# A change to a kernel

A Trainium2 kernel in Tile. Each change is traced through the code before it is run; then its result is given, and at the end why.

## The inputs

From the reference program:

~~~python
D_MODEL = 1024
BATCH = 1
SEQ = 2048
DEPTH = 1
CONV_CH = 512
CONV_WIDTH = 31
N_HEADS = 8
N_KV_HEADS = 2
HEAD_DIM = 64
WINDOW = 128
ATTN_BLOCK = 128
N_GROUPS = 4
EXPERTS_PER_GROUP = 8
N_EXPERTS = N_GROUPS * EXPERTS_PER_GROUP
EXPERT_TOP_K = 2
D_FF_EXPERT = 512
MOE_BLOCK = 128
NORM_EPS = 1e-6
Q_DIM = N_HEADS * HEAD_DIM
KV_DIM = N_KV_HEADS * HEAD_DIM
IN_COLS = 2 * CONV_CH + Q_DIM + 2 * KV_DIM + 2 * D_MODEL
kernel_name = "hybrid_conv_swa_sink_alibi_hiermoe"
_drawn_inputs = setup_inputs
def setup_inputs(seed: int = 0) -> dict:
    key = jax.random.key(seed)
    ks = jax.random.split(key, 24)
    f32 = jnp.float32
    def nrm(k, shape, scale):
        return jax.random.normal(k, shape, f32) * scale
    L = DEPTH
    return {
        "x": jax.random.normal(ks[0], (BATCH, SEQ, D_MODEL), f32),
        "g_mix": 1.0 + nrm(ks[1], (L, D_MODEL), 0.02),
        "w_in": nrm(ks[2], (L, D_MODEL, IN_COLS), D_MODEL ** -0.5),
        "w_dw": nrm(ks[3], (L, CONV_WIDTH, 1, CONV_CH), CONV_WIDTH ** -0.5),
        "b_dw": nrm(ks[4], (L, CONV_CH), 0.02),
        "ln_conv_g": 1.0 + nrm(ks[5], (L, CONV_CH), 0.02),
        "ln_conv_b": nrm(ks[6], (L, CONV_CH), 0.02),
        "sinks": nrm(ks[7], (L, N_HEADS), 0.5),
        "w_conv_out": nrm(ks[8], (L, CONV_CH, D_MODEL), CONV_CH ** -0.5),
        "w_attn_out": nrm(ks[9], (L, Q_DIM, D_MODEL), Q_DIM ** -0.5),
        "w_out": nrm(ks[10], (L, D_MODEL, D_MODEL), D_MODEL ** -0.5),
        "g_ffn": 1.0 + nrm(ks[11], (L, D_MODEL), 0.02),
        "w_group": nrm(ks[12], (L, D_MODEL, N_GROUPS), D_MODEL ** -0.5),
        "b_group": nrm(ks[13], (L, N_GROUPS), 0.01),
        "w_expert": nrm(ks[14], (L, D_MODEL, N_EXPERTS), D_MODEL ** -0.5),
        "b_expert": nrm(ks[15], (L, N_EXPERTS), 0.01),
        "w_gate": nrm(ks[16], (L, N_EXPERTS, D_MODEL, D_FF_EXPERT), D_MODEL ** -0.5),
        "w_up": nrm(ks[17], (L, N_EXPERTS, D_MODEL, D_FF_EXPERT), D_MODEL ** -0.5),
        "w_down": nrm(ks[18], (L, N_EXPERTS, D_FF_EXPERT, D_MODEL), D_FF_EXPERT ** -0.5),
        "g_final": 1.0 + nrm(ks[19], (D_MODEL,), 0.02),
    }
def setup_inputs(seed=0):
    import zlib
    import numpy as np
    out = dict(_drawn_inputs(seed))
    spreads = {}
    factors = {'g_mix': 3.146,
     'ln_conv_g': 10.199,
     'ln_conv_b': 11.262,
     'sinks': 37.742,
     'b_group': 24.378,
     'b_expert': 18.337,
     'g_final': 8.059,
     'b_dw': 6.489,
     'g_ffn': 4.526}
    for name, (base, spread) in spreads.items():
        noise = np.random.default_rng([zlib.crc32(name.encode()), seed]).standard_normal(out[name].shape)
        drawn = base * np.exp(spread * noise) if base else spread * noise
        out[name] = __import__('jax').numpy.asarray(drawn.astype(out[name].dtype))
    for name, factor in factors.items():
        out[name] = (out[name] * factor).astype(out[name].dtype)
    return out
~~~

## The kernel

This version passes the check below. Parts that the changes do not touch are left out, as marked.

~~~python
from contextlib import ExitStack
import concourse.bass as bass
import concourse.tile as tile
from concourse import mybir
from concourse._compat import with_exitstack
from concourse.masks import make_identity
F32 = mybir.dt.float32
F32R = mybir.dt.float32r
BF16 = mybir.dt.bfloat16
I32 = mybir.dt.int32
AF = mybir.ActivationFunctionType
OP = mybir.AluOpType
AX = mybir.AxisListType
ENG = mybir.EngineType
PSUM = bass.MemoryType.PSUM
T, D = 2048, 1024
CC, CW = 512, 31
NH, HD, WIN = 8, 64, 128
NG, EG, NE = 4, 8, 32
FF = 512
# ... lines 21 to 26 stand in the diff
NBMAX = T // 128
KD = D // 128
BIG = 1.0e30
def _f(ap):
    return ap.bitcast(F32)
def rsqrt(nc, pool, x, shape, scale, tag):
    V = nc.vector
    v = pool.tile(shape, F32, name=tag + "v")
    V.tensor_scalar(v, x, scale, EPS, op0=OP.mult, op1=OP.add)
    r = pool.tile(shape, F32, name=tag + "r")
    nc.scalar.activation(r, v, AF.Sqrt)
    V.reciprocal(r, r)
    V.tensor_tensor(v, v, r, OP.mult)
    V.tensor_tensor(v, v, r, OP.mult)
    V.tensor_scalar(v, v, -0.5, 1.5, op0=OP.mult, op1=OP.add)
    V.tensor_tensor(r, r, v, OP.mult)
    return r
class Dense:
    def __init__(self, tc, ctx, con, a, d):
        self.tc, self.nc, self.con, self.a, self.d = tc, tc.nc, con, a, d
        ec = ctx.enter_context
        self.xn = ec(tc.tile_pool(name="xn", bufs=1))
        self.gm = ec(tc.tile_pool(name="gm", bufs=24))
        self.raw = ec(tc.tile_pool(name="draw", bufs=3))
        self.whi = ec(tc.tile_pool(name="dwhi", bufs=3))
        self.wlo = ec(tc.tile_pool(name="dwlo", bufs=3))
        self.wk = ec(tc.tile_pool(name="dwk", bufs=1))
        self.sm = ec(tc.tile_pool(name="dsm", bufs=2))
        self.ps = ec(tc.tile_pool(name="dps", bufs=1, space=PSUM))
        wk = self.wk
        self.hist = wk.tile([128, 4, CW - 1], F32, name="hist")
        self.nc.vector.memset(self.hist, 0.0)
        self.khi, self.klo, self.vhi, self.vlo = [
            wk.tile([128, 128 + TC], F32R, name=n) for n in ("khi", "klo", "vhi", "vlo")]
        self.xhi, self.xlo = [self.xn.tile([128, KD, TC], F32R, name=n) for n in ("xhi", "xlo")]
        self.qhi, self.qlo = [wk.tile([128, 4, TC], F32R, name=n) for n in ("qhi", "qlo")]
    def unit(self, dt=F32):
        return self.gm.tile([128, CW - 1 + TC], dt, name="gm")
    def scratch(self):
        return self.wk.tile([128, TC], F32, name="sg", bufs=3)
    def mm(self):
        return self.ps.tile([128, 512], F32, name="mm", bufs=4)
    def tp(self):
        return self.ps.tile([128, 512], F32, name="tp", bufs=2)
# ... lines 71 to 87 stand in the diff
            (wh, wl), (xh, xl) = ws[k], xs[k]
            for i, (w, x) in enumerate(((wh, xh), (wh, xl), (wl, xh))):
# ... lines 90 to 136 stand in the diff
                next(self.bg[0])
# ... lines 138 to 172 stand in the diff
        self.acc.append(a)
        nc.vector.tensor_scalar(a, v[:, 0:TC], con.cw[:, t, 0:1], con.cw[:, t, CW:CW + 1], op0=OP.mult, op1=OP.add)
        yield
# ... lines 176 to 193 stand in the diff
        nc.scalar.activation(t2, rs, AF.Square)
# ... lines 195 to 317 stand in the diff
            nc.sync.dma_start(self.d.h[rows, :], hs[i])
            sq = self.scratch().bitcast(BF16)
            nc.scalar.activation(sq, hs[i], AF.Square, accum_out=ss[:, i:i + 1])
        rs = self.rstd(ss, NT, D)
        for i in range(NT):
# ... lines 323 to 350 stand in the diff
        def t(name, *s, dt=F32):
            return sm.tile([128, NT] + list(s), dt, name=name, bufs=1)
        def bc(ap, n):
            return ap.unsqueeze(2).to_broadcast([128, NT, n])
        def io(ap, n):
            return ap[:, 0:n].unsqueeze(1).to_broadcast([128, NT, n])
        def argmax(x, n, tag):
            mx = t(tag + "m")
            V.tensor_reduce(mx, x, AX.X, OP.max)
            eq = t(tag + "q", n)
            V.tensor_tensor(eq, x, bc(mx, n), OP.is_equal)
            V.tensor_tensor(eq, eq, io(con.iom, n), OP.mult)
            ix = t(tag + "i")
            V.tensor_reduce(ix, eq, AX.X, OP.min)
# ... lines 365 to 367 left out
        gl = L[:, :, 0:NG]
# ... lines 369 to 371 left out
        nc.scalar.activation(gs, gs, AF.Exp)
        pg = t("pg")
        V.tensor_reduce(pg, gs, AX.X, OP.add)
        V.reciprocal(pg, pg)
        em = t("em", NG, EG)
        el = L[:, :, NG:].rearrange("p i (g e) -> p i g e", e=EG)
        for i in range(NT):
            V.tensor_tensor(em[:, i], el[:, i], goh[:, i, :].unsqueeze(2).to_broadcast([128, NG, EG]), OP.mult)
        ei = t("ei", EG)
        V.tensor_reduce(ei, em.rearrange("p i g e -> p i e g"), AX.X, OP.add)
        m1, i1, o1 = argmax(ei, EG, "a")
        e2 = t("e2", EG)
        V.scalar_tensor_tensor(e2, o1, -BIG, ei, op0=OP.mult, op1=OP.add)
        m2, i2, _ = argmax(e2, EG, "b")
        ex = t("ex")
        V.tensor_tensor(ex, m2, m1, OP.subtract)
        nc.scalar.activation(ex, ex, AF.Exp)
        r = t("r")
        V.tensor_scalar(r, ex, 1.0, None, op0=OP.add)
        V.reciprocal(r, r)
        V.tensor_tensor(r, r, pg, OP.mult)
# ... lines 393 to 395 left out
        V.tensor_tensor(w[:, :, 1, 1], r, ex, OP.mult)
        nc.gpsimd.iota(ent[:, :, :, 0], pattern=[[128, NT], [0, 2]], base=c * TC, channel_multiplier=1)
        eid = t("eid", 2)
        gb = t("gb")
        V.tensor_scalar(gb, gix, float(EG), float(32 * EG + 32), op0=OP.mult, op1=OP.add)
        V.tensor_tensor(eid[:, :, 0], gb, i1, OP.add)
        V.tensor_tensor(eid[:, :, 1], gb, i2, OP.add)
        oh = t("oh", 2, NE)
        for k in range(2):
            V.tensor_tensor(oh[:, :, k, :], con.io32k.unsqueeze(1).to_broadcast([128, NT, NE]), bc(eid[:, :, k], NE),
                            OP.is_equal)
        A = t("A", NE, dt=BF16)
        V.tensor_tensor(A, oh[:, :, 0, :], oh[:, :, 1, :], OP.add)
        pp = self.tp()
        for i in range(NT):
# ... lines 411 to 414 left out
        o = pp[:, NT * NE:(NT + 1) * NE]
        for i in range(NT):
            nc.tensor.matmul(o, con.one, A[:, i, :], start=i == 0, stop=i == NT - 1)
        pos = t("pos", NE)
        V.tensor_tensor(pos, pp[:, 0:NT * NE].rearrange("p (i e) -> p i e", e=NE),
                        con.run.unsqueeze(1).to_broadcast([128, NT, NE]), OP.add)
        V.tensor_tensor(con.run, con.run, o, OP.add)
        for k in range(2):
            V.tensor_tensor(oh[:, :, k, :], oh[:, :, k, :], pos, OP.mult)
        sp = t("sp", 2)
        V.tensor_reduce(sp, oh, AX.X, OP.add)
# ... lines 426 to 429 left out
        V.tensor_copy(sh, si)
        rw = t("rw", 2)
        V.tensor_scalar(rw, eid, float(NBMAX), None, op0=OP.mult)
        V.scalar_tensor_tensor(rw, sp, float(NE * NBMAX), rw, op0=OP.mult, op1=OP.add)
        V.scalar_tensor_tensor(rw, sh, float(1 - 128 * NE * NBMAX), rw, op0=OP.mult, op1=OP.add)
        ri = t("ri", 2, dt=I32)
        V.tensor_copy(ri, rw)
        for i in range(NT):
            for k in range(2):
                st = nc.gpsimd.indirect_dma_start(
                    out=self.d.slots, out_offset=bass.IndirectOffsetOnAxis(ap=ri[:, i, k:k + 1], axis=0),
                    in_=ent[:, i, k, :], in_offset=None)
                for o in self.d.scat:
# ... lines 443 to 470 stand in the diff
        self.order = dict((i, i) for i in range(FIXED))
        ec = ctx.enter_context
        self.raw = ec(tc.tile_pool(name="raw", bufs=RAW, reuse_waits="tile"))
        self.w = ec(tc.tile_pool(name="w", bufs=WBUF, reuse_waits="tile"))
        wk = self.wk = ec(tc.tile_pool(name="mwk", bufs=1, reuse_waits="tile"))
        self.ps = ec(tc.tile_pool(name="mps", bufs=1, space=PSUM))
        self.W, self.sl, self.code = {}, {}, {}
    def setup(self):
        wk = self.wk
        self.h = wk.tile([128, FF], F32, name="h")
        self.pidx = wk.tile([128, 1], I32, name="pidx")
        self.xb = wk.tile([128, D], F32, name="xb")
        self.xe = wk.tile([128, D], F32, name="xe")
        for t in (self.xb, self.xe):
            self.nc.gpsimd.memset(t, 0.0)
    def split(self, hi, lo, src):
        self.nc.scalar.copy(hi, src)
        self.nc.vector.tensor_sub(lo, src, _f(hi))
# ... lines 489 to 491 left out
    def fetch(self, i, cs):
        out = []
        for c in cs if i < NE else ():
            r = self.raw.tile([128, 1024], F32, name="r")
            if c < KD:
                src = self.of((self.a.w_gate, self.a.w_up)[c % 2], i).rearrange("(k p) c -> p k c", p=128)
                self.nc.sync.dma_start(r.rearrange("p (k c) -> p k c", c=FF), src[:, c // 2 * 2:c // 2 * 2 + 2, :])
            else:
                src = self.of(self.a.w_down, i)
                self.nc.sync.dma_start(r, src[(c - KD) * 128:(c - KD + 1) * 128, :])
            w = self.w.tile([128, 2, 1024], F32R, name="w")
            self.W.setdefault(i, {})[c] = (w[:, 0, :], w[:, 1, :])
            out.append((w, r))
        return out
    def halve(self, ws):
        for w, r in ws:
            self.split(w[:, 0, :], w[:, 1, :], r)
    def load(self, i, cs):
        self.halve(self.fetch(i, cs))
    def load_slots(self, i):
        if i >= NE:
            return
        t = self.wk.tile([128, NBMAX, 2], I32, name="sl", bufs=4)
# ... lines 515 to 528 left out
    def px(self, base):
        return self.ps.tile([128, 512], F32, name="pxb" if base else "pxe", bufs=2)
    def pend_h(self, base):
        nc = self.nc
        ph = self.px(base)
        for f in range(4):
            nc.tensor.transpose(ph[:, f * 128:(f + 1) * 128], self.h[:, f * 128:(f + 1) * 128], self.con.ident)
        hi = self.wk.tile([128, 512], F32R, name="hThi")
        lo = self.wk.tile([128, 512], F32R, name="hTlo")
        self.split(hi, lo, ph)
        return hi, lo
    def down(self, W, hT):
        nc = self.nc
        py = [self.ps.tile([128, 512], F32, name=f"py{s}", bufs=1) for s in range(2)]
        for f in range(4):
            fs = slice(f * 128, (f + 1) * 128)
            whi, wlo = W[KD + f]
            for i, (h, w) in enumerate(((hT[0], whi), (hT[0], wlo), (hT[1], whi))):
# ... lines 547 to 557 left out
    def block(self, e, col, xg, pend, rest=(), mid=None, after=None, base=False):
        nc, con = self.nc, self.con
        tag = "b" if base else "e"
        xhi = self.wk.tile([128, D], F32R, name="xh" + tag)
        xlo = self.wk.tile([128, D], F32R, name="xl" + tag)
        def tx(s):
            pt = self.px(base)
# ... lines 565 to 567 left out
            ss = slice(s * 512, (s + 1) * 512)
            self.split(xhi[:, ss], xlo[:, ss], pt)
        pg = self.ps.tile([128, FF], F32, name="pg", bufs=1)
        pu = self.ps.tile([128, FF], F32, name="pu", bufs=1)
        def gate_up(k0, k1):
            W = self.W[e]
            for x, part in ((xhi, 0), (xhi, 1), (xlo, 0)):
                for k in range(k0, k1):
                    st, sp = k == 0 and x is xhi and part == 0, k == KD - 1 and x is xlo
# ... lines 577 to 590 left out
        py = self.down(pend, hT) if pend is not None else None
# ... lines 592 to 600 left out
    def run(self):
        tc, nc = self.tc, self.nc
        self.load_slots(0)
        self.load_slots(1)
        self.gather(self.col(0, 0)[0], self.xb)
        for e in range(NE):
            v = self.code[e]
            more = v > NE + NE - 1
            for case in tc.Switch({ENG.Pool: more}, 2):
                if case == 1:
                    self.gather(self.col(e, 1)[0], self.xe)
            nxt = []
            def early():
                self.load_slots(e + 2)
                if e + 1 < NE:
                    self.gather(self.col(e + 1, 0)[0], self.xb)
            def after():
                nxt.extend(self.fetch(e + 1, range(AHEAD)))
                for case in tc.Switch({ENG.Activation: more, ENG.DVE: more}, 2):
                    if case == 0:
                        self.halve(nxt)
            self.block(e, self.col(e, 0), self.xb, self.W.get(e - 1), range(AHEAD, 12),
                       early, after, True)
            self.W.pop(e - 1, None)
            self.extra(e, 1, v, nxt)
        self.scatter(self.down(self.W[NE - 1], self.pend_h(True)))
    def extra(self, e, b, v, nxt):
        tc = self.tc
        with tc.If(v > b * NE + NE - 1):
            if b < 4:
                def mid():
# ... lines 632 to 641 left out
def expert_order(tc, pool, con, pt):
# ... lines 643 to 646 left out
    V.scalar_tensor_tensor(kr, con.run, big, con.io32k, op0=OP.mult, op1=OP.add)
# ... lines 648 to 655 left out
    last = float(NE - FIXED - 1)
# ... lines 657 to 666 left out
    V.tensor_scalar(nbf, con.run, 127.0, None, op0=OP.add)
# ... lines 668 to 678 left out
class NS:
    pass
def constants(tc, ctx, a):
    nc = tc.nc
    con = NS()
    p = ctx.enter_context(tc.tile_pool(name="con", bufs=1))
    con.pool = p
    con.ident = p.tile([128, 128], F32, name="ident")
    make_identity(nc, con.ident)
    con.eps = p.tile([128, 1], F32, name="eps")
    nc.vector.memset(con.eps, EPS)
    con.io32k = p.tile([128, NE], F32, name="io32k")
    nc.gpsimd.iota(con.io32k, pattern=[[1, NE]], base=0, channel_multiplier=0, allow_small_or_imprecise_dtypes=True)
    con.late = p.tile([128, NE], F32, name="late")
    nc.vector.memset(con.late, 1.0)
    nc.vector.memset(con.late[:, 0:FIXED], -1.0)
    con.pid = p.tile([128, 2], F32, name="pid")
    nc.gpsimd.iota(con.pid[:, 0:1], pattern=[[0, 1]], base=0, channel_multiplier=1, allow_small_or_imprecise_dtypes=True)
    nc.vector.tensor_scalar(con.pid[:, 1:2], con.pid[:, 0:1], float(FIXED), None, op0=OP.is_ge)
    con.run = p.tile([128, NE], F32, name="run")
    nc.vector.memset(con.run, 0.0)
    return con
def dense_constants(tc, ctx, con, a, dn):
    nc = tc.nc
    p = ctx.enter_context(tc.tile_pool(name="dcon", bufs=1))
    con.mean = p.tile([128, 128], F32, name="mean")
    nc.vector.memset(con.mean, 1.0 / CC)
    con.one = p.tile([128, 128], BF16, name="one")
    nc.vector.memset(con.one, 1.0)
    con.tri = p.tile([128, 128], BF16, name="tri")
    nc.gpsimd.affine_select(con.tri, con.one, [[1, 128]], OP.is_gt, 0.0, base=0, channel_multiplier=-1)
    con.bias = p.tile([128, NH, 2 * WIN], BF16, name="bias")
    con.iom = p.tile([128, EG], F32, name="iom")
    nc.gpsimd.iota(con.iom, pattern=[[1, EG]], base=-32, channel_multiplier=0, allow_small_or_imprecise_dtypes=True)
    con.sel = p.tile([128, 36], F32, name="sel")
    nc.vector.tensor_copy(con.sel, con.ident[:, 0:36])
    nc.vector.tensor_add(con.sel, con.sel, con.ident[:, 36:72])
    con.gffn = p.tile([128, D], F32, name="gffn")
    nc.scalar.dma_start(con.gffn, a.g_ffn.to_broadcast([128, D]))
    con.sinks = p.tile([128, NH], F32, name="sinks")
    nc.scalar.dma_start(con.sinks, a.sinks.to_broadcast([128, NH]))
    con.br = p.tile([128, 36], F32, name="br")
    nc.scalar.dma_start(con.br[:, 0:NG], a.b_group.to_broadcast([128, NG]))
    nc.scalar.dma_start(con.br[:, NG:], a.b_expert.to_broadcast([128, NE]))
    con.cw = p.tile([128, 4, CW + 3], F32, name="cw")
    con.gmix = p.tile([128, D], F32, name="gmix")
    nc.scalar.dma_start(con.gmix, a.g_mix.to_broadcast([128, D]))
    con.wr = p.tile([128, KD, 128], F32R, name="wr")
    rel = dn.scratch()[:, 0:2 * WIN]
# ... lines 728 to 730 left out
    for h in range(NH):
        nc.vector.tensor_scalar(con.bias[:, h, :], rel, -2.0 ** (-8.0 * (h + 1) / NH), None, op0=OP.mult)
    rows = dn.scratch()[0:CW + 3, :]
    nc.scalar.dma_start(rows[0:CW, :], a.w_dw)
    nc.scalar.dma_start(rows[CW:CW + 1, :], a.b_dw)
    nc.scalar.dma_start(rows[CW + 1:CW + 2, :], a.ln_conv_g)
    nc.scalar.dma_start(rows[CW + 2:CW + 3, :], a.ln_conv_b)
    for t in range(4):
        pc = dn.tp()[:, 0:CW + 3]
        nc.tensor.transpose(pc, rows[:, t * 128:(t + 1) * 128], con.ident[0:CW + 3, 0:CW + 3])
        nc.vector.tensor_copy(con.cw[:, t, :], pc)
    wr = dn.scratch()[:, 0:KD * 36].rearrange("p (k c) -> p k c", c=36)
    nc.scalar.dma_start(wr[:, :, 0:NG], a.w_group.rearrange("(k p) c -> p k c", p=128))
    nc.scalar.dma_start(wr[:, :, NG:], a.w_expert.rearrange("(k p) c -> p k c", p=128))
    z = dn.scratch()[:, 0:KD * 56].rearrange("p (k c) -> p k c", c=56)
    nc.vector.memset(z, 0.0)
    nc.vector.tensor_copy(con.wr[:, :, 72:128], z)
    nc.vector.tensor_copy(con.wr[:, :, 0:36], wr)
    nc.vector.tensor_sub(con.wr[:, :, 36:72], wr, _f(con.wr[:, :, 0:36]))
@with_exitstack
def block_kernel(ctx, tc, x, g_mix, w_in, w_dw, b_dw, ln_conv_g, ln_conv_b, sinks, w_conv_out, w_attn_out, w_out,
                 g_ffn, w_group, b_group, w_expert, b_expert, w_gate, w_up, w_down, g_final, out, dbg=None):
    nc = tc.nc
    a = NS()
    a.x, a.g_mix, a.w_in, a.w_dw = x[0], g_mix, w_in[0], w_dw.rearrange("o w i c -> (o w i) c")
    a.b_dw, a.ln_conv_g, a.ln_conv_b, a.sinks = b_dw, ln_conv_g, ln_conv_b, sinks
    a.w_conv_out, a.w_attn_out, a.w_out = w_conv_out[0], w_attn_out[0], w_out[0]
    a.g_ffn, a.w_group, a.b_group, a.w_expert, a.b_expert = g_ffn, w_group[0], b_group, w_expert[0], b_expert
    a.w_gate, a.w_up, a.w_down = w_gate[0], w_up[0], w_down[0]
    d = NS()
    d.h = nc.dram_tensor("h_scratch", [T + 128, D], F32, kind="Internal").ap()
    d.xn2 = nc.dram_tensor("xn2_scratch", [T, D], F32, kind="Internal").ap()
    d.slots = nc.dram_tensor("slot_scratch", [128 * NE * NBMAX, 2], I32, kind="Internal").ap()
    d.scat = []
    con = constants(tc, ctx, a)
    sv = d.slots.rearrange("(p c) w -> p c w", p=128)
    with tc.tile_pool(name="init", bufs=1) as ip:
        e = ip.tile([128, NE * NBMAX, 2], I32, name="empty")
        nc.vector.memset(e, 0)
        nc.gpsimd.iota(e[:, :, 0], pattern=[[0, NE * NBMAX]], base=T, channel_multiplier=1)
        nc.scalar.dma_start(sv, e)
        z = ip.tile([128, D], F32, name="zero")
        nc.vector.memset(z, 0.0)
        nc.scalar.dma_start(d.h[T:T + 128, :], z)
# ... lines 775 to 781 stand in the diff
        m.load(0, range(AHEAD))
        m.setup()
        m.row = expert_order(tc, mo, con, m.ps.tile([128, 512], F32, name="pxe", bufs=2))
        with tc.manual_schedule(engines={ENG.PE, ENG.Activation, ENG.DVE, ENG.Pool}):
            m.run()
    fp = ctx.enter_context(tc.tile_pool(name="fin", bufs=4))
    fc = ctx.enter_context(tc.tile_pool(name="finc", bufs=1))
    gf = fc.tile([128, D], F32, name="gf")
    nc.scalar.dma_start(gf, g_final.unsqueeze(0).to_broadcast([128, D]))
    for i in range(T // 128):
        rows = slice(i * 128, (i + 1) * 128)
        t = fp.tile([128, D], F32, name="ft")
        nc.sync.dma_start(t, d.h[rows, :])
        sq = fp.tile([128, D], F32, name="fsq", bufs=2)
        ss = fp.tile([128, 1], F32, name="fss")
        nc.scalar.activation(sq, t, AF.Square, accum_out=ss)
        rs = rsqrt(nc, fp, ss, [128, 1], 1.0 / D, "f")
        nc.vector.scalar_tensor_tensor(t, t, rs, gf, op0=OP.mult, op1=OP.mult)
        nc.sync.dma_start(out[0, rows, :], t)
_INS = ['x', 'g_mix', 'w_in', 'w_dw', 'b_dw', 'ln_conv_g', 'ln_conv_b', 'sinks', 'w_conv_out', 'w_attn_out', 'w_out',
        'g_ffn', 'w_group', 'b_group', 'w_expert', 'b_expert', 'w_gate', 'w_up', 'w_down', 'g_final']
_OUTS = [((1, 2048, 1024), 'float32')]
def kernel(**inputs):
# ... lines 805 to 807 left out
    from concourse import mybir as _mybir
    from concourse.bass_utils import run_bass_kernel_spmd as _run
    nc = _bacc.Bacc("TRN2", target_bir_lowering=False, num_devices=1)
    arrays, args = {}, []
    for name in _INS:
        arr = _np.ascontiguousarray(inputs[name])
        arrays[f"in_{name}_dram"] = arr
        args.append(nc.dram_tensor(f"in_{name}_dram", arr.shape, _mybir.dt.from_np(arr.dtype), kind="ExternalInput").ap())
    for i, (shape, dtype) in enumerate(_OUTS):
        dt = _mybir.dt.from_np(_np.dtype(dtype))
        args.append(nc.dram_tensor(f"out_{i}_dram", shape, dt, kind="ExternalOutput").ap())
# ... lines 819 to 822 left out
~~~

## The check

Each version is built for the chip and then run in the instruction-level simulator with its race detector on. The run must end, and the outputs must be finite and agree with the reference within bounds. A version can fail by a data race, a semaphore race, a deadlock, NaN or inf, wrong values, a read of memory that it has not written, or a refusal by the build. The simulator fills memory that was never written with NaN and refuses most reads of bytes that still belong to an earlier tile. Tile gives a tile its slot at its first write; tiles of one tag take their slots in the order in which the code first writes them, while other ready work may be reordered; a deadlock over slots is found when the kernel is built. The race detector takes semaphore waits and drains, with what follows from them, as order. Queue order serves between TensorE's matmuls and transposes, except in the row-tile case below; on another engine it does not order a compute instruction's write after an earlier compute instruction's read, whatever the distance. It also counts as data races, when nothing orders them, two engines on one PSUM bank and 32-partition quadrant, reads included; two matmuls from different row tiles of one tiling mode into one bank and quadrant; and two Pool instructions in which different Q7 cores both read or both write the same 16 partitions, the cores being counted from each operand's start partition. A wait on an engine's compute instruction covers its earlier compute instructions. Most reads of SBUF or PSUM bytes last written under another tensor's name are refused, padding included.

## Change 1, to the kernel above

~~~diff
--- before.py
+++ after.py
@@ -21,6 +21,8 @@
 EPS = 1e-6
 TC = 512
 NCH = T // TC
+FILL_A, FILL_B, FILL_C, FILL_F = 3, 3, 3, 5
+NORM_AT = 5
 NT = TC // 128
 RAW, WBUF, AHEAD = 8, 17, 4
 FIXED = 2
@@ -71,17 +73,57 @@
     def split(self, hi, lo, src):
         self.nc.scalar.copy(hi, src)
         self.nc.vector.tensor_sub(lo, src, _f(hi))
-    def weights(self, parts):
-        raw = self.raw.tile([128, 1024], F32, name="raw")
-        for dst, src in parts:
-            self.nc.sync.dma_start(dst(raw), src)
-        hi = self.whi.tile([128, 1024], F32R, name="whi")
-        lo = self.wlo.tile([128, 1024], F32R, name="wlo")
-        self.split(hi, lo, raw)
-        return hi, lo
-    def wcols(self, w, c0):
-        src = w.rearrange("(k p) c -> p k c", p=128)[:, :, c0:c0 + 128]
-        return self.weights([(lambda r: r.rearrange("p (k c) -> p k c", c=128), src)])
+    def plan(self):
+        win = self.a.w_in.rearrange("(k p) c -> p k c", p=128)
+        def cols(w, c0, n, s0=0):
+            return (lambda r: r.rearrange("p (k c) -> p k c", c=128)[:, :, s0:s0 + n],
+                    w[:, :, c0:c0 + n])
+        def wide(w, cs, p0=0, p1=128):
+            return (lambda r: r.rearrange("p (k c) -> p k c", c=256)[p0:p1], w[:, :, cs])
+        conv = [[[cols(win, c0 + t * 128, 128)] for c0 in (CC, 0)] for t in range(4)]
+        q0 = 2 * CC
+        mid = [[cols(win, q0 + 512, 128)], [cols(win, q0 + 640, 128)]]
+        for j in range(4):
+            mid.append([cols(win, q0 + (j + 4 * s) * HD, HD, s0=s * HD) for s in range(2)])
+        for j in range(KD):
+            for s in range(2):
+                mid.append([cols(win, q0 + 768 + s * D + j * 128, 128)])
+        wao = self.a.w_attn_out.rearrange("(s j p) c -> s p j c", s=2, p=HD)
+        wco = self.a.w_conv_out.rearrange("(k p) c -> p k c", p=128)
+        for j in range(0, KD, 2):
+            cs = slice(j * 128, (j + 2) * 128)
+            mid.append([wide(wao[s], cs, 64 * s, 64 * s + 64) for s in range(2)])
+        for j in range(0, KD, 2):
+            mid.append([wide(wco, slice(j * 128, (j + 2) * 128))])
+        wo = self.a.w_out.rearrange("(k p) c -> p k c", p=128)
+        out = [[[wide(wo[:, 4 * s:4 * s + 4, :], slice(q * 256, (q + 1) * 256))] for s in range(2)] for q in range(4)]
+        for t in range(4):
+            yield from conv[t]
+        for c in range(NCH):
+            yield from mid
+            for q in range(4):
+                if c + 1 < NCH:
+                    yield from conv[q]
+                yield from out[q]
+    def fetch(self):
+        parts = next(self.wplan, None)
+        if parts:
+            raw = self.raw.tile([128, 1024], F32, name="raw")
+            for dst, src in parts:
+                self.nc.sync.dma_start(dst(raw), src)
+            self.wraw.append(raw)
+    def halve(self):
+        if self.wraw:
+            raw = self.wraw.pop(0)
+            hi = self.whi.tile([128, 1024], F32R, name="whi")
+            lo = self.wlo.tile([128, 1024], F32R, name="wlo")
+            self.split(hi, lo, raw)
+            self.wready.append((hi, lo))
+    def weights(self):
+        w = self.wready.pop(0)
+        self.fetch()
+        self.halve()
+        return w
     def prod3(self, out, ws, xs):
         n = len(ws)
         for k in range(n):
@@ -90,47 +132,45 @@
                 self.nc.tensor.matmul(out, w, x, start=k == 0 and i == 0, stop=k == n - 1 and i == 2)
     def rstd(self, ss, n, cnt):
         return rsqrt(self.nc, self.sm, ss, [128, n], 1.0 / cnt, "rs")
-    def norm_in(self, c):
+    def norm_x(self, c, i):
         nc, con = self.nc, self.con
-        for i in range(NT):
-            x = self.wk.tile([128, D], F32, name="x", bufs=2)
-            nc.sync.dma_start(x, self.a.x[c * TC + i * 128:c * TC + (i + 1) * 128, :])
-            sq = self.scratch().bitcast(BF16)
-            ss = self.sm.tile([128, 1], F32, name="ss")
-            nc.scalar.activation(sq, x, AF.Square, accum_out=ss)
-            rs = self.rstd(ss, 1, D)
-            nc.vector.scalar_tensor_tensor(x, x, rs, con.gmix, op0=OP.mult, op1=OP.mult)
-            for s in range(2):
-                p = self.tp()
-                for k in range(4):
-                    nc.tensor.transpose(p[:, k * 128:(k + 1) * 128], x[:, (4 * s + k) * 128:(4 * s + k + 1) * 128],
-                                        con.ident)
-                dst = (slice(None), slice(4 * s, 4 * s + 4), slice(i * 128, (i + 1) * 128))
-                self.split(self.xhi[dst], self.xlo[dst], p.rearrange("p (k t) -> p k t", t=128))
-        self.xT = [(self.xhi[:, k, :], self.xlo[:, k, :]) for k in range(KD)]
-    def proj(self, c0=None, w=None):
-        if w is None:
-            w = self.wcols(self.a.w_in, c0)
-        hi, lo = w
+        x = self.wk.tile([128, D], F32, name="x", bufs=2)
+        nc.sync.dma_start(x, self.a.x[c * TC + i * 128:c * TC + (i + 1) * 128, :])
+        sq = self.scratch().bitcast(BF16)
+        ss = self.sm.tile([128, 1], F32, name="ss")
+        nc.scalar.activation(sq, x, AF.Square, accum_out=ss)
+        rs = self.rstd(ss, 1, D)
+        nc.vector.scalar_tensor_tensor(x, x, rs, con.gmix, op0=OP.mult, op1=OP.mult)
+        return x
+    def norm_t(self, i, x):
+        for s in range(2):
+            p = self.tp()
+            for k in range(4):
+                self.nc.tensor.transpose(p[:, k * 128:(k + 1) * 128], x[:, (4 * s + k) * 128:(4 * s + k + 1) * 128],
+                                         self.con.ident)
+            dst = (slice(None), slice(4 * s, 4 * s + 4), slice(i * 128, (i + 1) * 128))
+            self.split(self.xhi[dst], self.xlo[dst], p.rearrange("p (k t) -> p k t", t=128))
+    def proj(self):
+        hi, lo = self.weights()
         p = self.mm()
-        self.prod3(p, [(hi[:, k * 128:(k + 1) * 128], lo[:, k * 128:(k + 1) * 128]) for k in range(KD)], self.xT)
+        self.prod3(p, [(hi[:, k * 128:(k + 1) * 128], lo[:, k * 128:(k + 1) * 128]) for k in range(KD)],
+                   [(self.xhi[:, k, :], self.xlo[:, k, :]) for k in range(KD)])
         return p
-    def conv_in(self, c, t):
+    def conv_in(self, t, fill):
         nc = self.nc
-        pg = self.proj(CC + t * 128)
+        pg = self.proj()
         sg = self.scratch()
         nc.scalar.activation(sg, pg, AF.Sigmoid)
-        self.behind(self.CONV_STEP)
-        pa = self.proj(t * 128)
+        self.behind(fill)
+        pa = self.proj()
         v = self.unit()
         nc.gpsimd.tensor_copy(v[:, 0:CW - 1], self.hist[:, t, :])
+        self.behind(fill)
         nc.vector.tensor_mul(v[:, CW - 1:], pa, sg)
         nc.gpsimd.tensor_copy(self.hist[:, t, :], v[:, TC:])
-        self.behind(self.CONV_STEP)
         if t == 0:
             self.acc = []
         self.bg.append(self.conv(t, v))
-    CONV_STEP = 5
     def behind(self, n):
         while n and self.bg:
             try:
@@ -138,35 +178,38 @@
                 n -= 1
             except StopIteration:
                 self.bg.pop(0)
+    def put(self, *steps):
+        self.side.extend(steps)
+    def step(self, n=1):
+        for _ in range(n):
+            if self.side:
+                self.side.pop(0)()
     def qkv(self, c):
         nc, con = self.nc, self.con
-        win = self.a.w_in.rearrange("(k p) c -> p k c", p=128)
-        q0 = 2 * CC
         if c:
             for t in (self.khi, self.klo, self.vhi, self.vlo):
                 nc.scalar.copy(t[:, 0:128], _f(t[:, TC:]))
-        p = self.proj(q0 + 512)
+        p = self.proj()
+        self.step()
+        self.behind(FILL_B)
         self.split(self.khi[:, 128:], self.klo[:, 128:], p)
-        self.behind(self.CONV_STEP)
-        p = self.proj(q0 + 640)
+        p = self.proj()
+        self.step()
+        self.behind(FILL_B)
         vc = self.scratch()
         nc.scalar.copy(vc, p)
-        pv = self.tp()
-        for i in range(NT):
-            nc.tensor.transpose(pv[:, i * 128:(i + 1) * 128], vc[:, i * 128:(i + 1) * 128], con.ident)
-        self.split(self.vhi[:, 128:], self.vlo[:, 128:], pv)
-        self.behind(self.CONV_STEP)
         for j in range(4):
-            parts = []
-            for s in range(2):
-                cs = q0 + (j + 4 * s) * HD
-                parts.append((lambda r, s=s: r.rearrange("p (k c) -> p k c", c=128)[:, :, s * HD:(s + 1) * HD],
-                              win[:, :, cs:cs + HD]))
-            p = self.proj(w=self.weights(parts))
+            p = self.proj()
+            if j == 0:
+                pv = self.tp()
+                for i in range(NT):
+                    nc.tensor.transpose(pv[:, i * 128:(i + 1) * 128], vc[:, i * 128:(i + 1) * 128], con.ident)
+                self.split(self.vhi[:, 128:], self.vlo[:, 128:], pv)
+            self.step()
+            self.behind(FILL_B)
             nc.scalar.activation(self.qhi[:, j, :], p, AF.Copy, scale=HD ** -0.5)
             nc.vector.scalar_tensor_tensor(self.qlo[:, j, :], p, HD ** -0.5, _f(self.qhi[:, j, :]),
                                            op0=OP.mult, op1=OP.subtract)
-            self.behind(self.CONV_STEP)
     def conv(self, t, v):
         nc, con = self.nc, self.con
         a = self.unit()[:, :TC]
@@ -176,18 +219,19 @@
         for j in range(1, CW):
             nc.vector.scalar_tensor_tensor(a, v[:, j:j + TC], con.cw[:, t, j:j + 1], a, op0=OP.mult, op1=OP.add)
             yield
-    def conv_norm(self, c):
+    def conv_norm(self):
         nc, con = self.nc, self.con
         pm = self.mm()
         for t in range(4):
             nc.tensor.matmul(pm, con.mean, self.acc[t], start=t == 0, stop=t == 3)
+        yield
+        pv = self.mm()
         for t in range(4):
             nc.vector.tensor_sub(self.acc[t], self.acc[t], pm)
-        pv = self.mm()
-        for t in range(4):
             sq = self.scratch()
             nc.scalar.activation(sq, self.acc[t], AF.Square)
             nc.tensor.matmul(pv, con.mean, sq, start=t == 0, stop=t == 3)
+        yield
         rs, t2 = self.scratch(), self.scratch()
         nc.scalar.activation(rs, pv, AF.Sqrt, bias=con.eps)
         nc.vector.reciprocal(rs, rs)
@@ -195,123 +239,179 @@
         nc.vector.scalar_tensor_tensor(t2, pv, EPS, t2, op0=OP.add, op1=OP.mult)
         nc.vector.tensor_scalar(t2, t2, -0.5, 1.5, op0=OP.mult, op1=OP.add)
         nc.vector.tensor_mul(rs, rs, t2)
+        yield
         self.y = []
         for t in range(4):
-            a = self.acc[t]
-            nc.vector.tensor_mul(a, a, rs)
-            nc.scalar.activation(a, a, AF.Silu, bias=con.cw[:, t, CW + 2:CW + 3], scale=con.cw[:, t, CW + 1:CW + 2])
+            nc.vector.tensor_mul(self.acc[t], self.acc[t], rs)
+        for t in range(4):
+            nc.scalar.activation(self.acc[t], self.acc[t], AF.Silu, bias=con.cw[:, t, CW + 2:CW + 3],
+                                 scale=con.cw[:, t, CW + 1:CW + 2])
+        yield
+        for t in range(4):
             hi, lo = self.unit(F32R)[:, :TC], self.unit(F32R)[:, :TC]
-            self.split(hi, lo, a)
+            self.split(hi, lo, self.acc[t])
             self.y.append((hi, lo))
-    def gate(self, j):
-        g = []
-        for s in range(2):
-            p = self.proj(2 * CC + 768 + s * D + j * 128)
-            t = self.unit()[:, :TC]
-            self.nc.scalar.activation(t, p, AF.Sigmoid)
-            g.append(t)
-            self.behind(self.CONV_STEP)
-        self.gates.append(g)
-    def attend(self, c, n, kv):
-        nc, con, wk, sm = self.nc, self.con, self.wk, self.sm
-        first = c == 0 and n == 0
-        k0 = 128 if first else 0
-        ps_ = slice(64 * kv, 64 * kv + 64)
-        qs = slice(n * 128, n * 128 + 128)
-        ks = slice(n * 128 + k0, n * 128 + 256)
-        S = wk.tile([128, 4, 256], F32, name="h", bufs=NT)
-        sink = con.sinks[:, kv * 4:kv * 4 + 4]
-        m = sm.tile([128, 4], F32, name="m")
+            if t == 1:
+                yield
+    def gate(self):
+        p = self.proj()
+        t = self.unit()[:, :TC]
+        self.gates.append(t)
+        return t, p
+    def at(self, c, i):
+        s = NS()
+        s.n, s.kv = i // 2, i % 2
+        s.k0 = 128 if c == 0 and s.n == 0 else 0
+        s.ps = slice(64 * s.kv, 64 * s.kv + 64)
+        s.qs = slice(s.n * 128, s.n * 128 + 128)
+        return s
+    def scores(self, s):
+        s.S = self.wk.tile([128, 4, 256], F32, name="h", bufs=NT)
+        ks = slice(s.n * 128 + s.k0, s.n * 128 + 256)
+        s.sc = []
         for pair in range(2):
             p = self.ps.tile([128, 2, 256], F32, name="sc", bufs=2)
+            s.sc.append(p)
             for hh in range(2):
                 j = pair * 2 + hh
                 ops = ((self.qhi, self.khi), (self.qhi, self.klo), (self.qlo, self.khi))
                 for i, (q, k) in enumerate(ops):
-                    nc.tensor.matmul(p[:, hh, k0:], q[ps_, j, qs], k[ps_, ks], start=i == 0, stop=i == 2)
-            for hh in range(2):
-                j = pair * 2 + hh
-                nc.vector.tensor_tensor_reduce(S[:, j, k0:], p[:, hh, k0:], con.bias[:, kv * 4 + j, k0:], 1.0,
-                                               sink[:, j:j + 1], OP.add, OP.max, m[:, j:j + 1])
+                    self.nc.tensor.matmul(p[:, hh, s.k0:], q[s.ps, j, s.qs], k[s.ps, ks], start=i == 0, stop=i == 2)
+    def softmax(self, s):
+        nc, con, sm = self.nc, self.con, self.sm
+        S, k0, kv = s.S, s.k0, s.kv
+        sink = con.sinks[:, kv * 4:kv * 4 + 4]
+        m = sm.tile([128, 4], F32, name="m")
+        for j in range(4):
+            nc.vector.tensor_tensor_reduce(S[:, j, k0:], s.sc[j // 2][:, j % 2, k0:], con.bias[:, kv * 4 + j, k0:],
+                                           1.0, sink[:, j:j + 1], OP.add, OP.max, m[:, j:j + 1])
         nm = sm.tile([128, 4], F32, name="nm")
         nc.vector.tensor_scalar(nm, m, -1.0, None, op0=OP.mult)
+        es = sm.tile([128, 4], F32, name="es")
+        nc.vector.tensor_tensor(es, sink, nm, OP.add)
         den = sm.tile([128, 4], F32, name="den")
+        nc.scalar.activation(es, es, AF.Exp)
         for j in range(4):
             nc.scalar.activation(S[:, j, k0:], S[:, j, k0:], AF.Exp, bias=nm[:, j:j + 1], accum_out=den[:, j:j + 1])
-        es = sm.tile([128, 4], F32, name="es")
-        nc.vector.tensor_tensor(es, sink, nm, OP.add)
-        nc.scalar.activation(es, es, AF.Exp)
-        nc.vector.tensor_tensor(den, den, es, OP.add)
-        rd = sm.tile([128, 4], F32, name="rd")
-        nc.vector.reciprocal(rd, den)
+        s.den, s.es = den, es
+    def scaled(self, s):
+        nc = self.nc
+        nc.vector.tensor_tensor(s.den, s.den, s.es, OP.add)
+        rd = self.sm.tile([128, 4], F32, name="rd")
+        nc.vector.reciprocal(rd, s.den)
         for j in range(4):
-            nc.vector.tensor_scalar(S[:, j, k0:], S[:, j, k0:], rd[:, j:j + 1], None, op0=OP.mult)
-        PT = {}
-        for kb in range(1 if first else 0, 2):
+            nc.vector.tensor_scalar(s.S[:, j, s.k0:], s.S[:, j, s.k0:], rd[:, j:j + 1], None, op0=OP.mult)
+    def probs_t(self, s):
+        s.kbs = range(1 if s.k0 else 0, 2)
+        s.P = []
+        for kb in s.kbs:
             p = self.tp()
             for j in range(4):
-                nc.tensor.transpose(p[:, j * 128:(j + 1) * 128], S[:, j, kb * 128:(kb + 1) * 128], con.ident)
-            hi = wk.tile([128, 512], F32R, name="phi", bufs=2)
-            lo = wk.tile([128, 512], F32R, name="plo", bufs=2)
+                self.nc.tensor.transpose(p[:, j * 128:(j + 1) * 128], s.S[:, j, kb * 128:(kb + 1) * 128],
+                                         self.con.ident)
+            hi = self.wk.tile([128, 512], F32R, name="phi", bufs=2)
+            lo = self.wk.tile([128, 512], F32R, name="plo", bufs=2)
             self.split(hi, lo, p)
-            PT[kb] = (hi, lo)
-        o = self.mm()
-        kbs = sorted(PT)
-        self.prod3(o, [(self.vhi[:, (n + kb) * 128:(n + kb + 1) * 128], self.vlo[:, (n + kb) * 128:(n + kb + 1) * 128])
-                       for kb in kbs], [PT[kb] for kb in kbs])
-        src = o[ps_, :].rearrange("p (j q) -> p j q", q=128)
-        self.split(self.qhi[ps_, :, qs], self.qlo[ps_, :, qs], src)
+            s.P.append((hi, lo))
+    def values(self, s):
+        s.o = self.mm()
+        self.prod3(s.o, [tuple(v[:, (s.n + kb) * 128:(s.n + kb + 1) * 128] for v in (self.vhi, self.vlo))
+                         for kb in s.kbs], s.P)
+    def heads(self, s):
+        src = s.o[s.ps, :].rearrange("p (j q) -> p j q", q=128)
+        self.split(self.qhi[s.ps, :, s.qs], self.qlo[s.ps, :, s.qs], src)
+    def mix(self, c):
+        nc = self.nc
+        self.gates = []
+        cur, last = self.at(c, 0), None
+        self.scores(cur)
+        self.softmax(cur)
+        self.scaled(cur)
+        norm = self.conv_norm()
+        for i in range(8):
+            nxt = self.at(c, i + 1) if i < 7 else None
+            if nxt:
+                self.scores(nxt)
+            ta, pa = self.gate()
+            if last:
+                self.heads(last)
+            if nxt:
+                self.softmax(nxt)
+            nc.scalar.activation(ta, pa, AF.Sigmoid)
+            self.step()
+            if i >= NORM_AT:
+                next(norm, None)
+            self.behind(FILL_C)
+            if nxt:
+                self.scaled(nxt)
+            self.probs_t(cur)
+            tb, pb = self.gate()
+            nc.scalar.activation(tb, pb, AF.Sigmoid)
+            self.step()
+            self.behind(FILL_C)
+            if i == NORM_AT - 1:
+                self.behind(1000)
+            if i >= NORM_AT:
+                next(norm, None)
+            self.values(cur)
+            cur, last = nxt, cur
+        for _ in norm:
+            pass
+        self.heads(last)
     def merge_attn(self, c):
         nc = self.nc
-        wao = self.a.w_attn_out.rearrange("(s j p) c -> s p j c", s=2, p=HD)
         for j in range(0, KD, 2):
-            cs = slice(j * 128, (j + 2) * 128)
-            r3 = lambda r: r.rearrange("p (k c) -> p k c", c=256)
-            hi, lo = self.weights([(lambda r: r3(r)[0:64], wao[0, :, :, cs]), (lambda r: r3(r)[64:128], wao[1, :, :, cs])])
+            hi, lo = self.weights()
+            if c + 1 < NCH:
+                x = self.norm_x(c + 1, j // 2)
             for s in range(2):
                 p = self.mm()
                 self.prod3(p, self.wtiles(hi, lo, s), [(self.qhi[:, k, :], self.qlo[:, k, :]) for k in range(4)])
-                ga = self.gates[j + s][1]
+                ga = self.gates[2 * (j + s) + 1]
                 nc.vector.tensor_mul(ga, ga, p)
+            if c + 1 < NCH:
+                self.norm_t(j // 2, x)
     @staticmethod
     def wtiles(hi, lo, s):
         return [(hi[:, k * 256 + s * 128:k * 256 + (s + 1) * 128], lo[:, k * 256 + s * 128:k * 256 + (s + 1) * 128])
                 for k in range(4)]
     def merge_conv(self, c):
         nc = self.nc
-        wco = self.a.w_conv_out.rearrange("(k p) c -> p k c", p=128)
         self.mg = []
         for j in range(0, KD, 2):
-            cs = slice(j * 128, (j + 2) * 128)
-            hi, lo = self.weights([(lambda r: r.rearrange("p (k c) -> p k c", c=256), wco[:, :, cs])])
+            hi, lo = self.weights()
             for s in range(2):
                 p = self.mm()
                 self.prod3(p, self.wtiles(hi, lo, s), self.y)
-                gc, ga = self.gates[j + s]
+                gc, ga = self.gates[2 * (j + s):2 * (j + s) + 2]
                 nc.vector.tensor_mul(p, gc, p)
                 nc.vector.tensor_add(p, ga, p)
                 mh, ml = self.unit(F32R)[:, :TC], self.unit(F32R)[:, :TC]
                 self.split(mh, ml, p)
                 self.mg.append((mh, ml))
-    def out_proj(self, c):
-        nc, con, wk = self.nc, self.con, self.wk
-        hs = []
+    def out_proj(self, c, q):
+        nc = self.nc
+        if q == 0:
+            self.hs = []
+            for i in range(NT):
+                h = self.wk.tile([128, D], F32, name="h", bufs=NT)
+                nc.sync.dma_start(h, self.a.x[c * TC + i * 128:c * TC + (i + 1) * 128, :])
+                self.hs.append(h)
+        cs = slice(q * 256, (q + 1) * 256)
+        ws = []
+        for s in range(2):
+            hi, lo = self.weights()
+            ws += [(hi[:, k * 256:(k + 1) * 256], lo[:, k * 256:(k + 1) * 256]) for k in range(4)]
         for i in range(NT):
-            h = wk.tile([128, D], F32, name="h", bufs=NT)
-            nc.sync.dma_start(h, self.a.x[c * TC + i * 128:c * TC + (i + 1) * 128, :])
-            hs.append(h)
-        wo = self.a.w_out.rearrange("(k p) c -> p k c", p=128)
-        for q in range(4):
-            cs = slice(q * 256, (q + 1) * 256)
-            ws = []
-            for s in range(2):
-                hi, lo = self.weights([(lambda r: r.rearrange("p (k c) -> p k c", c=256), wo[:, 4 * s:4 * s + 4, cs])])
-                ws += [(hi[:, k * 256:(k + 1) * 256], lo[:, k * 256:(k + 1) * 256]) for k in range(4)]
-            for i in range(NT):
-                p = self.mm()
-                ts = slice(i * 128, (i + 1) * 128)
-                self.prod3(p[:, :256], [(mh[:, ts], ml[:, ts]) for mh, ml in self.mg], ws)
-                nc.vector.tensor_add(hs[i][:, cs], hs[i][:, cs], p[:, :256])
+            p = self.mm()
+            ts = slice(i * 128, (i + 1) * 128)
+            self.prod3(p[:, :256], [(mh[:, ts], ml[:, ts]) for mh, ml in self.mg], ws)
+            if i % 2:
+                self.behind(FILL_F)
+            nc.vector.tensor_add(self.hs[i][:, cs], self.hs[i][:, cs], p[:, :256])
+    def norm_h(self, c):
+        nc, con = self.nc, self.con
+        hs = self.hs
         ss = self.sm.tile([128, NT], F32, name="ss")
         for i in range(NT):
             rows = slice(c * TC + i * 128, c * TC + (i + 1) * 128)
@@ -323,28 +423,41 @@
             rows = slice(c * TC + i * 128, c * TC + (i + 1) * 128)
             nc.vector.scalar_tensor_tensor(hs[i], hs[i], rs[:, i:i + 1], con.gffn, op0=OP.mult, op1=OP.mult)
             nc.sync.dma_start(self.d.xn2[rows, :], hs[i])
-        self.hs = hs
     def router(self, c):
         nc, con, wk, sm = self.nc, self.con, self.wk, self.sm
-        pl = self.mm()
-        for k in range(KD):
+        st = NS()
+        hs = self.hs
+        def turn(k):
             p = self.tp()
             for i in range(NT):
-                nc.tensor.transpose(p[:, i * 128:(i + 1) * 128], self.hs[i][:, k * 128:(k + 1) * 128], con.ident)
+                nc.tensor.transpose(p[:, i * 128:(i + 1) * 128], hs[i][:, k * 128:(k + 1) * 128], con.ident)
             hi = wk.tile([128, 512], F32R, name="phi", bufs=2)
             lo = wk.tile([128, 512], F32R, name="plo", bufs=2)
             self.split(hi, lo, p)
-            nc.tensor.matmul(pl, con.wr[:, k, :], hi, start=k == 0, stop=False)
-            nc.tensor.matmul(pl, con.wr[:, k, :], lo, start=False, stop=k == KD - 1)
-        lt = self.scratch()
-        nc.scalar.copy(lt, pl)
-        pt = self.tp()
-        for i in range(NT):
-            nc.tensor.matmul(pt[:, i * 36:(i + 1) * 36], lt[:, i * 128:(i + 1) * 128], con.sel, start=True, stop=True)
-        L = sm.tile([128, NT, 36], F32, name="L", bufs=1)
-        ptv = pt[:, 0:NT * 36].rearrange("p (i e) -> p i e", e=36)
-        nc.vector.tensor_tensor(L, ptv, con.br.unsqueeze(1).to_broadcast([128, NT, 36]), OP.add)
-        self.route(c, L)
+            return hi, lo
+        def logits(k, x):
+            if k == 0:
+                st.pl = self.mm()
+            nc.tensor.matmul(st.pl, con.wr[:, k, :], x[0], start=k == 0, stop=False)
+            nc.tensor.matmul(st.pl, con.wr[:, k, :], x[1], start=False, stop=k == KD - 1)
+        def pair(k):
+            if k:
+                logits(k - 2, st.x[0])
+                logits(k - 1, st.x[1])
+            if k < KD:
+                st.x = turn(k), turn(k + 1)
+        def last():
+            lt = self.scratch()
+            nc.scalar.copy(lt, st.pl)
+            pt = self.tp()
+            for i in range(NT):
+                nc.tensor.matmul(pt[:, i * 36:(i + 1) * 36], lt[:, i * 128:(i + 1) * 128], con.sel, start=True,
+                                 stop=True)
+            L = sm.tile([128, NT, 36], F32, name="L", bufs=1)
+            ptv = pt[:, 0:NT * 36].rearrange("p (i e) -> p i e", e=36)
+            nc.vector.tensor_tensor(L, ptv, con.br.unsqueeze(1).to_broadcast([128, NT, 36]), OP.add)
+            self.route(c, L)
+        return [lambda: self.norm_h(c)] + [lambda k=k: pair(k) for k in range(0, KD + 1, 2)] + [last]
     def route(self, c, L):
         nc, con, sm = self.nc, self.con, self.sm
         V = nc.vector
@@ -443,28 +556,31 @@
                     self.tc.declare_no_dep(st.ins, o.ins, reason="rows of another assignment")
                 self.d.scat.append(st)
     def run(self):
-        self.bg = []
-        self.norm_in(0)
+        self.bg, self.side = [], []
+        self.wplan, self.wraw, self.wready = self.plan(), [], []
+        x = [self.norm_x(0, 0)]
+        for _ in range(3):
+            self.fetch()
+        for i in range(NT):
+            if i + 1 < NT:
+                x.append(self.norm_x(0, i + 1))
+            self.norm_t(i, x[i])
+            if i >= 2:
+                self.halve()
+        self.fetch()
+        for t in range(4):
+            self.conv_in(t, FILL_A)
         for c in range(NCH):
-            self.gates = []
-            for t in range(0 if c == 0 else 2, 4):
-                self.conv_in(c, t)
             self.qkv(c)
-            for i in range(8):
-                self.gate(i)
-                if i == 6:
-                    self.behind(1000)
-                    self.conv_norm(c)
-                self.attend(c, i // 2, i % 2)
+            self.mix(c)
             self.merge_attn(c)
             self.merge_conv(c)
-            if c + 1 < NCH:
-                self.norm_in(c + 1)
-            self.out_proj(c)
-            if c + 1 < NCH:
-                for t in range(2):
-                    self.conv_in(c + 1, t)
-            self.router(c)
+            for q in range(4):
+                if c + 1 < NCH:
+                    self.conv_in(q, FILL_F)
+                self.out_proj(c, q)
+            self.side = self.router(c)
+        self.step(1000)
 class Moe:
     def __init__(self, tc, ctx, con, a, d):
         self.tc, self.nc, self.con, self.a, self.d = tc, tc.nc, con, a, d
@@ -775,7 +891,8 @@
     with ExitStack() as dctx:
         dn = Dense(tc, dctx, con, a, d)
         dense_constants(tc, dctx, con, a, dn)
-        dn.run()
+        with tc.manual_schedule(engines={ENG.PE, ENG.Activation, ENG.DVE}):
+            dn.run()
     with ExitStack() as mctx:
         mo = mctx.enter_context(tc.tile_pool(name="ord", bufs=1))
         m = Moe(tc, mctx, con, a, d)
~~~

### Trace

1. Hunks in order.
- Constants: adds `FILL_A, FILL_B, FILL_C, FILL_F = 3, 3, 3, 5` and `NORM_AT = 5`.
- Weights: `plan` lists every weight tile; `fetch`, `halve` and `weights` prefetch through tags `raw`, `whi`, `wlo` (3 slots each).
- Norm, projection, convolution: `norm_in` becomes `norm_x` and `norm_t`; `proj` takes the next planned weight; `conv_in` takes a fill count.
- `put` and `step` run queued side work; `qkv` delays the v transposes.
- `conv_norm` becomes a generator over `mm`, `sg` and `gm`; `gate` returns one `gm` tile.
- `attend` is split into `scores`, `softmax`, `scaled`, `probs_t`, `values`, `heads`, driven by `mix` (tags `h`, `sc`, `tp`, `mm`, `phi`, `plo`).
- `merge_attn` and `merge_conv` index a flat gates list, with next-chunk norms inside `merge_attn`; `out_proj` goes per quarter; `norm_h` is split off; `router` returns closures.
- `run` is reordered, and the dense phase sits under `manual_schedule` for PE, Activation and DVE.

2. Does the plan order match the consumers? `plan` yields 8 conv tiles, then per chunk 2 k/v, 4 q, 16 gate, 4 attn and 4 conv-out, then `conv[q]` before `out[q]`. `run` consumes four `conv_in` (2 each), `qkv` (6), `mix` (16), `merge_attn` (4), `merge_conv` (4), then `conv_in(q)` before `out_proj(c, q)`. The counts agree, and on the last chunk both sides skip conv. `conv[t]` lists `(CC, 0)`, so the sigmoid half comes first as before. Gate tile `2*j + s` matches `self.gates[2 * (j + s) + 1]` and its partner. The lambdas in `cols` and `wide` bind their own arguments.

3. Prefetch slots. Startup fetches r0–r2, halves r0 and r1 at i = 2 and 3, then fetches r3, which reuses r0's slot. That leaves two ready and two raw. Each `weights()` pops one, fetches one (three raws at most) and halves one: current plus two ready is three `whi`. In `proj` the previous tile's matmuls are already issued.

4. `out_proj` calls `weights()` twice before any matmul. Is that a cycle? The second call's split needs a fourth `whi`, so Activation and DVE stall until w1's matmuls end, at i = 3. PE needs w1, w2, `mg` and four `mm` banks. `bufs=4`, and earlier `mm` tiles were read before this point: pg by Sigmoid, pa by `tensor_mul`, the previous quarter by `tensor_add`. All four groups can finish without DVE, so w1 is freed. No cycle there.

5. Side work. `router` returns 1 + 5 + 1 = 7 closures. `qkv` calls `step()` six times, so `pair(6)`, the last reader of `hs`, is issued as the fifth, before `scores` takes the four `h` slots. `last` runs at the first step of `mix`. `st.pl` then holds one `mm` bank beside short-lived ones.

6. Convolution completeness. One conv takes 31 steps, four take 124. In chunk 0 the fills before i = 4 ends give 18 + 18 + 30 = 66, and `if i == NORM_AT - 1: self.behind(1000)` finishes the rest. `self.acc` has four entries when `conv_norm` first reads it at i = 5.

7. `gm` has 24 slots (`bufs=24`), shared by conv inputs, accumulators, gates, y and merged tiles. Baseline by the removed code: `conv_norm(c)` ran at `i == 6` after `gate(6)`, so 14 gates were live. At its last `split`, 14 gates + 6 y + accumulator 3 + hi and lo make 23; after the last gates, 16 + 8 = 24. It fitted.

8. New timing of the generator. It has five yields: after pm; after pv; after rs; after the Silu loop; and `if t == 1: yield` inside the y loop. `mix` calls `next(norm, None)` twice per trip for i = 5, 6, 7:
- i = 5: yields 1 and 2.
- i = 6: yields 3 and 4.
- i = 7, first call: y for t = 0 and 1, yield 5.
- i = 7, second call: y for t = 2 and 3, end.
Before the second call of i = 7, `tb, pb = self.gate()` and `nc.scalar.activation(tb, pb, AF.Sigmoid)` have written the sixteenth gate.

9. Count of live `gm` tiles at i = 7. The v tiles are dead, since all convs have ended.
- First call: 15 gates + 4 accumulators = 19; t = 0 adds two, 21, and accumulator 0 dies; t = 1 peaks at 22 and leaves 15 + 2 + 4 = 21.
- Gate 16: 22.
- t = 2: hi and lo make 24; accumulator 2 dies after its `tensor_sub`, 23.
- t = 3: hi makes 24 (16 gates, 7 y, accumulator 3). lo would be the 25th.

10. Can any slot free before lo of t = 3 is written? Accumulator 3 is read by that very `tensor_sub(lo, src, _f(hi))`, so it cannot be released first. Odd gates are updated in place in `merge_attn` (`nc.vector.tensor_mul(ga, ga, p)`) and last read in `merge_conv`; even gates are read only in `merge_conv`. Every read there needs a product p over `self.y`, whose k = 3 term includes this lo. The seven y tiles are likewise read only in `merge_conv`. So every holder of a slot waits on the tile that wants one. The cycle follows from the data together with the order in which the code first writes the `gm` tiles, not just from the manual order, and arises in chunk 0.

11. Could the count be one too high through a tile already released or of another tag? `unit` names every tile `gm`, and the F32R calls use the same pool. `self.gates` is reset per chunk and holds exactly 16 tiles, all read later. The removed version peaks at exactly 24 by the same accounting, so nothing is slack.

12. Remaining places. PSUM tags sum to 4 `mm` + 2 `tp` + 2 `sc` = 8 banks. `sc` is read by `softmax` before the next `scores`. pm, pv, a gate and o fit in four `mm`. `heads` overwrites q columns of block n and half kv only after that block's scores are issued. No further fault shows.

13. Weighing: the 25th `gm` tile is needed on every schedule in the first chunk, and its slot depends on work that needs it. The build's slot allocation should find the cycle before any value is computed. The forecast is deadlock.

Verdict before the run: it deadlocks (chance of passing: 5 in 100).

### Result

The version deadlocked.

~~~text
DeadlockException: Deadlock detected!
Tile x_2136 (needed by I-2137, InstDMACopy from kernel.py::138) is waiting for a slot of tag 'x' (without tag= or offset=, a tile's tag is its name) of pool 'dwk' (bufs=2); all of that tag's slots are held by x_2010, x_2073.
Tile gm_1992 (needed by I-1994, InstTensorTensor from kernel.py::75) is waiting for a slot of tag 'gm' (without tag= or offset=, a tile's tag is its name) of pool 'gm' (bufs=24); all of that tag's slots are held by gm_1045, gm_1114, gm_1169, gm_1247, gm_1305, gm_1383, gm_1441, gm_1520, gm_1552, gm_1637, gm_1717, gm_1790, gm_1874, gm_1923, gm_1927, gm_1928, gm_1931, gm_1932, gm_1985, gm_1987, gm_1988, gm_1991, gm_923, gm_990.
Tile raw_2067 (needed by I-2068, InstDMACopy from kernel.py::113) is waiting for a slot of tag 'raw' (without tag= or offset=, a tile's tag is its name) of pool 'draw' (bufs=3); all of that tag's slots are held by raw_1891, raw_1953, raw_2004.
If the tiles on a line above must be live at the same time, raise bufs= for their tag or give some of them another tag.
  line 936, in kernel: with _tile.TileContext(nc) as tc:
~~~

## Trying a fix

Steps 8 to 10 found it: gm_1992, wanted by the tensor_sub of I-1994, is the 25th tile of step 9, and the 24 listed holders fill bufs=24. The x and raw lines are waits behind it. The yield at t == 1 must go, so gate 16 starts after accumulator 3 dies.

~~~diff
--- before.py
+++ after.py
@@ -252,6 +252,4 @@
             self.split(hi, lo, self.acc[t])
             self.y.append((hi, lo))
-            if t == 1:
-                yield
     def gate(self):
         p = self.proj()
~~~

Now the first norm call of i = 7 finishes y beside 15 gates: 15 gates, 6 y, accumulator 3, hi and lo make exactly 24. Accumulator 3 then dies and gate 16 makes 24 again. Merging frees two gates per pair of merged tiles; 16 merged, four v and four accumulators also make 24. No space is added. The remaining risk is a second fault hidden behind the deadlock, under the new manual order. Chance of passing: 85 in 100.

The patched version passed the check.

The run confirms that the patched kernel builds and passes the whole check, manual order included; it was not run on a chip. The patch cures the fault for the check, since peak demand on `gm` falls to its slots. It gives up the pause between the two halves of y, so the last two splits now precede the final gate projection. A further slot for `gm` would be another place to mend, untested and dependent on SBUF room.

## Why change 1 failed

A tile waits until a slot of its tag is released, and a slot is released only after the last access to the tile in it. The 24 slots come from the code's `bufs=24` and the message. Before the change, `conv_norm(c)` ran whole at `i == 6`, with 14 gates written, so the last split and the later gates fitted.

On a chip. The build stops while the instructions are being ordered, so no program exists and nothing reaches a chip.

The trace in hindsight. One sentence of step 10 is too strong: the y tiles are not read only in `merge_conv`, since each hi is also read by the `tensor_sub` in its own `split`. Their last reads are in `merge_conv`, so the step's conclusion stands. Steps 8 to 10 decide the case and hold in that conclusion. Step 7's baseline recounts to 23, then 24. The patched version keeps the double `weights()` of `out_proj`, so its pass settles step 4's doubt there, and also the raw and PSUM slot doubts of steps 3 and 12 for the check. The trace named no second fault, and the run showed none.

To carry over. When a generator's advances are interleaved with other users of one pool tag, find which trip each yield falls on and count the tag's live tiles at that point, including inputs that the waiting instruction itself still reads.
